# A change to a kernel

A Trainium2 kernel in raw Bass. Each change is traced through the code before it is run; then its result is given, and at the end why.

## The inputs

From the reference program:

~~~python
D_MODEL = 1024
BATCH = 1
SEQ = 256
DEPTH = 2
DEC_BATCH = 1
DEC_SEQ = 64
PAST_LEN = 512
CHUNK = 64
POOL_WINDOWS = (2, 4, 8, 16)
N_POOL_GROUPS = len(POOL_WINDOWS)
POOL_GW = D_MODEL // N_POOL_GROUPS
POOL_BUF = max(POOL_WINDOWS) - 1
WINDOW = 128
N_BACK = WINDOW // CHUNK
HEAD_DIM = 64
N_HEADS = D_MODEL // HEAD_DIM
N_KV_HEADS = 4
GROUP = N_HEADS // N_KV_HEADS
D_FF = 7 * D_MODEL // 2
N_EXPERTS = 8
TOP_K = 2
PLE_DIM = 256
EPS = 1e-6
N_A = DEPTH // 2
N_B = DEPTH - N_A
N_DENSE = (DEPTH + 1) // 2
N_MOE = DEPTH // 2
NEG = -1e30
kernel_name = 'yoco_pool_swa_sink_stream_step'
_drawn_inputs = setup_inputs
def setup_inputs(seed: int = 0) -> dict:
    key = jax.random.key(seed)
    ks = iter(jax.random.split(key, 40))
    f32 = jnp.float32
    def nrm(shape, scale=1.0):
        return jax.random.normal(next(ks), shape, f32) * scale
    kv_buf = _kv_buf_len()
    kvw = N_KV_HEADS * HEAD_DIM
    qw = N_HEADS * HEAD_DIM
    return {
        'x_prompt': nrm((BATCH, SEQ, D_MODEL)),
        'x_sample': nrm((DEC_BATCH, DEC_SEQ, D_MODEL)),
        'state_pool': nrm((N_A, DEC_BATCH, POOL_BUF, D_MODEL)),
        'cache_k': nrm((DEC_BATCH, kv_buf, N_KV_HEADS, HEAD_DIM)),
        'cache_v': nrm((DEC_BATCH, kv_buf, N_KV_HEADS, HEAD_DIM)),
        'p_prompt': nrm((DEPTH, BATCH, SEQ, PLE_DIM)),
        'p_sample': nrm((DEPTH, DEC_BATCH, DEC_SEQ, PLE_DIM)),
        'g_mix': 1.0 + nrm((DEPTH, D_MODEL), 0.05),
        'g_ffn': 1.0 + nrm((DEPTH, D_MODEL), 0.05),
        'g_ple': 1.0 + nrm((DEPTH, D_MODEL), 0.05),
        'g_kv': 1.0 + nrm((D_MODEL,), 0.05),
        'g_final': 1.0 + nrm((D_MODEL,), 0.05),
        'w_pool': nrm((N_A, N_POOL_GROUPS, POOL_GW, POOL_GW), POOL_GW ** -0.5),
        'pool_scale': 1.0 + nrm((N_A, D_MODEL), 0.1),
        'w_q': nrm((N_B, D_MODEL, qw), D_MODEL ** -0.5),
        'b_q': nrm((N_B, qw), 0.02),
        'w_k': nrm((D_MODEL, kvw), D_MODEL ** -0.5),
        'b_k': nrm((kvw,), 0.02),
        'w_v': nrm((D_MODEL, kvw), D_MODEL ** -0.5),
        'b_v': nrm((kvw,), 0.02),
        'w_o': nrm((N_B, qw, D_MODEL), qw ** -0.5),
        'sinks': nrm((N_B, N_HEADS), 0.5),
        'w1_dense': nrm((N_DENSE, D_MODEL, D_FF), D_MODEL ** -0.5),
        'w3_dense': nrm((N_DENSE, D_MODEL, D_FF), D_MODEL ** -0.5),
        'w2_dense': nrm((N_DENSE, D_FF, D_MODEL), D_FF ** -0.5),
        'w_router': nrm((N_MOE, D_MODEL, N_EXPERTS), D_MODEL ** -0.5),
        'b_router': nrm((N_MOE, N_EXPERTS), 0.01),
        'w1_moe': nrm((N_MOE, N_EXPERTS, D_MODEL, D_FF), D_MODEL ** -0.5),
        'w3_moe': nrm((N_MOE, N_EXPERTS, D_MODEL, D_FF), D_MODEL ** -0.5),
        'w2_moe': nrm((N_MOE, N_EXPERTS, D_FF, D_MODEL), D_FF ** -0.5),
        'w_ple_proj': nrm((DEPTH, PLE_DIM, D_MODEL), PLE_DIM ** -0.5),
        'w_ple_gate': nrm((DEPTH, D_MODEL, D_MODEL), D_MODEL ** -0.5),
    }
def setup_inputs(seed=0):
    import zlib
    import numpy as np
    out = dict(_drawn_inputs(seed))
    spreads = {}
    factors = {'g_ple': 2.957, 'b_q': 8.0, 'b_k': 3.053, 'sinks': 34.518, 'b_router': 4.858, 'b_v': 2.674}
    for name, (base, spread) in spreads.items():
        noise = np.random.default_rng([zlib.crc32(name.encode()), seed]).standard_normal(out[name].shape)
        drawn = base * np.exp(spread * noise) if base else spread * noise
        out[name] = __import__('jax').numpy.asarray(drawn.astype(out[name].dtype))
    for name, factor in factors.items():
        out[name] = (out[name] * factor).astype(out[name].dtype)
    return out
~~~

## The kernel

This version passes the check below. Parts that the changes do not touch are left out, as marked.

~~~python
import concourse.bass as bass
from concourse import mybir
from contextlib import ExitStack
F32 = mybir.dt.float32
F32R = mybir.dt.float32r
BF16 = mybir.dt.bfloat16
I32 = mybir.dt.int32
U32 = mybir.dt.uint32
ALU = mybir.AluOpType
ACT = mybir.ActivationFunctionType
AX = mybir.AxisListType
P = 128
D, TP, TS = 1024, 256, 64
T = TP + TS
KC = D // P
# ... lines 16 to 39 left out
SEQ = [("g", 0), ("u", 0)]
# ... lines 41 to 57 left out
def build(nc, A):
    ctx = ExitStack()
    with ctx:
# ... lines 61 to 64 left out
        PS = ctx.enter_context(nc.psum_tensor("PS", [P, 8, 512], F32))
        raw = sb("raw", [P, NRAW, UNIT])
        Sh, Sl = sb("Sh", [P, NSPL, UNIT], F32R), sb("Sl", [P, NSPL, UNIT], F32R)
        NA = 12 * T
        Ah, Al = sb("Ah", [P, NA], F32R), sb("Al", [P, NA], F32R)
# ... lines 70 to 110 left out
        y_dram = nc.dram_tensor("y_dram", (T + P, D), F32, kind="Internal").ap()
        rows_dram = nc.dram_tensor("rows_dram", (T, D), F32, kind="Internal").ap()
        cnt = sb("cnt", [1, 4])
        extra = sb("extra", [1, 1], I32)
        def view(t, a, n, k=None):
            v = t[:, a:a + n]
            return v if k is None else v.rearrange("p (k n) -> p k n", k=k)
        sq3 = view(sq, 0, KC * T, KC)
        Ah3, Al3 = view(Ah, 0, KC * T, KC), view(Al, 0, KC * T, KC)
        PA = (KC * T, 3072)
        xrows, hrows = view(G, 0, 3 * D, 3), view(G, 3 * D, 3 * D, 3)
        gB = view(G, 6 * D, D)
        steady, first = view(G, 7 * D, 4 * BAND, 4), view(G, 7 * D + 4 * BAND, 4 * BAND, 4)
        tail, head = view(G, 7 * D + 8 * BAND, 4 * TS, 4), view(G, 7 * D + 8 * BAND + 4 * TS, 16)
        ssq, std3, rs = view(st, 16, 3), view(st, 19, 3), view(st, 22, 3)
        sg, gmt = view(sq, 0, 2 * T, 2), view(sq, 2 * T, 2 * T, 2)
        rstd2 = rstd[:, None, :].broadcast_to([P, 2, T])
        def operand(a, s, c):
            return view(a, KC * T + T * c, T) if s == 3 and c < 3 else view(a, T * c, T)
        guT = view(G, 0, FC * T, FC)
        GUOFF = [2 * T * n for n in (5, 0, 1, 2, 5, 0, 2, 5)]
        sig, gtm, ep3s = view(G, 0, 2 * T, 2), view(G, 2 * T, 2 * T, 2), (view(G, 4 * T, KC * T, KC), sq3)
        xw, yrows = view(G, 4 * T, KC * T, KC), view(G, 12 * T, 3 * D, 3)
# ... lines 134 to 136 left out
        qT = view(G, 0, KC * T, KC)
        kTt = view(G, KC * T, 2 * NKEY, 2)
        vv = view(G, KC * T + 2 * NKEY, 1024, 4)
        pb0 = KC * T + 2 * NKEY + 1024
        pp = view(G, pb0, 4 * 384, 4)
        psm = view(G, pb0 + 4 * 384, 512, 2)
        vT = view(sq, 0, 2 * T, 2)
        pTr = view(sq, 0, 2048, 4)
        hrow = view(G, pb0, 3 * D, 3)
        xrow = view(G, FC * T - D, D)
        yrow = view(G, pb0 - 640, D)
        yback = view(G, FC * T - 4 * D, 3 * D, 3)
        sgm, gum = view(G, 0, 1024, 2), view(G, 1024, 1024, 2)
        yout = hT[:, :, :].rearrange("p k t -> p (k t)")[:, 0:1024]
        xgh, xgl = view(Ah, 0, KC * P, KC), view(Al, 0, KC * P, KC)
        gth, gtl = view(Ah, 1024, 1024, 8), view(Al, 1024, 1024, 8)
# ... lines 153 to 167 left out
        h_ready, hh_ready, hl_ready = sem("h_ready"), sem("hh_ready"), sem("hl_ready")
# ... lines 169 to 179 left out
        hrow_done, hrow_ready = sem("hrow_done"), sem("hrow_ready")
        ixs_ready, ixn_ready, empty_ready = sem("ixs_ready"), sem("ixn_ready"), sem("empty_ready")
        rows_stored, xrow_loaded, ix_ready, sn_ready, fetch_begun = sem("rows_stored"), sem("xrow_loaded"), sem("ix_ready"), sem("sn_ready"), sem("fetch_begun")
        msilu_done, gum_ready, t_done, th_ready, tl_ready = (sem(n) for n in ("msilu_done", "gum_ready", "t_done", "th_ready", "tl_ready"))
        P_ready, gath_done, xh_ready, xl_ready, slots_done, gs_ready = (sem(n) for n in (
            "P_ready", "gath_done", "xh_ready", "xl_ready", "slots_done", "gs_ready"))
# ... lines 186 to 193 left out
        def _(sp):
            def load(q, src, r=0):
                if q >= NRAW:
                    sp.wait_ge(lo_ready, r * NRAW + (q - NRAW + 1))
                if not isinstance(r, int):
                    sp.sem_inc(slots_freed, 1)
# ... lines 200 to 280 left out
        def _(pool):
# ... lines 282 to 300 left out
                                        pattern=[[1, BAND]], channel_multiplier=-1))
                if g == 0:
                    pool.wait_ge(inv_ready, 1)
                    pool.affine_select(out=head, in_=inv[:, :], compare_op=ALU.is_ge, fill=0.0, base=0,
                                       pattern=[[1, 16]], channel_multiplier=-1).then_inc(head_ready, 1)
            pool.iota(iota[:, :], pattern=[[1, T]], base=0, channel_multiplier=0,
                      allow_small_or_imprecise_dtypes=True).then_inc(consts, 1)
            pool.iota(slot[:, :], pattern=[[0, 1]], base=0, channel_multiplier=1,
                      allow_small_or_imprecise_dtypes=True).then_inc(consts, 1)
            pool.iota(tg[:, :, 0], pattern=[[0, 3]], base=0, channel_multiplier=1,
                      allow_small_or_imprecise_dtypes=True).then_inc(consts, 1)
            pool.iota(tg[:, :, 1], pattern=[[P, 3]], base=-T, channel_multiplier=0,
                      allow_small_or_imprecise_dtypes=True).then_inc(consts, 1)
            pool.wait_ge(consts, 4)
            pool.affine_select(out=tri[:, :], in_=ones[:, :], compare_op=ALU.is_gt, fill=0.0, base=0,
                               pattern=[[1, P]], channel_multiplier=-1).then_inc(consts, 1)
            pool.memset(rt[:, 2, 2:4], -1.0).then_inc(consts, 1)
            pool.memset(onesb[:, :], 1.0).then_inc(consts, 1)
            pool.wait_ge(consts, 11)
            pool.tensor_copy(trib[:, :], tri[:, :]).then_inc(consts, 1)
            pool.wait_ge(consts, 12)
            pool.memset(lg[:, :, :], 0.0).then_inc(consts, 1)
            pool.wait_ge(hrows_ready, 3)
            pool.dma_start(A["pool_prompt"], hrows[P - HIST:P, 1, :]).then_inc(pool_stored, 16)
            pool.dma_start(A["pool_sample"], hrows[TS - HIST:TS, 2, :]).then_inc(pool_stored, 16)
            pool.wait_ge(unit_done, Q_PROJ + 1)
            pool.memset(xrow, 0.0).then_inc(consts, 1)
            pool.wait_ge(consts, NCONST + 2)
            for t in range(4):
                r = TS if t == 2 else P
                a = P * t - (P - TS if t == 3 else 0)
# ... lines 332 to 338 stand in the diff
            pool.wait_ge(rpart_ready, 1)
            pool.tensor_tensor(rrest[:, :], rsc[:, :], tg[:, :, 5], ALU.subtract).then_inc(rpart_ready, 1)
            pool.wait_ge(rpart_ready, 2)
            pool.tensor_copy(tg[:, :, 6], rrest[:, :]).then_inc(rpart_ready, 1)
            pool.wait_ge(rpart_ready, 3)
            pool.tensor_tensor(tg[:, :, 7], rrest[:, :], tg[:, :, 6], ALU.subtract).then_inc(rpart_ready, 1)
            pool.wait_ge(rows_stored, 96)
            pool.wait_ge(y_summed, 64)
            gather_rows(1)
            pool.wait_ge(gate_ready, 1)
            pool.tensor_copy(gpart[:, :, :, 0], gate[:, :, :]).then_inc(gpart_ready, 1)
            pool.wait_ge(gpart_ready, 1)
            pool.tensor_tensor(grest[:, :, :], gate[:, :, :], gpart[:, :, :, 0], ALU.subtract).then_inc(gpart_ready, 1)
            pool.wait_ge(gpart_ready, 2)
            pool.tensor_copy(gpart[:, :, :, 1], grest[:, :, :]).then_inc(gpart_ready, 1)
            pool.wait_ge(gpart_ready, 3)
            pool.tensor_tensor(gpart[:, :, :, 2], grest[:, :, :], gpart[:, :, :, 1], ALU.subtract).then_inc(gpart_ready, 1)
            pool.wait_ge(routed, 1)
            m = pool.value_load(extra[0:1, 0:1], min_val=0, max_val=2)
            with pool.Fori(0, m * NE + (NE - 1)) as i:
                pool.wait_ge(gath_done, i * 2 + 2)
                gather_rows(i + 2)
                pool.wait_ge(ixs_ready, i + 1)
                pool.wait_ge(y_ready, i * 2 + 4)
                pool.sem_inc(fetch_begun, 1)
                pool.indirect_dma_start(y_dram, bass.IndirectOffsetOnAxis(ixs[:, 0:1], 0), yrow, None,
                                        compute_op=ALU.add).then_inc(y_summed, 16)
            end = m * (NE * RND) + (NE - 1) * RND
            q = Q_MOE + NU + 3
            pool.wait_ge(lo_ready, end * NRAW + q)
            for half in range(2):
# ... lines 370 to 375 left out
        def _(act):
            act.sem_inc(sq_ready, KC)
            act.sem_inc(std_ready, 1)
            act.sem_inc(silu_done, 2)
            act.sem_inc(y_ready, 2)
            def hi(q, r=0):
# ... lines 382 to 384 left out
                for o in (0, UNIT // 2):
                    nc.scalar.activation(Sh[:, q % NSPL, o:o + UNIT // 2], raw[:, q % NRAW, o:o + UNIT // 2], ACT.Copy).then_inc(hi_ready, 1)
# ... lines 387 to 401 left out
            def weighted(g, k, c0, c1):
                out = hT if k == 4 else xw
                for c in range(c0, c1):
                    act.wait_ge(x_ready, KC * (k - 1) + c + 1)
                    nc.scalar.activation(out[:, c, :], xT[:, c, :], ACT.Copy, scale=vec[:, g, c:c + 1]).then_inc(h_ready, 1)
            def high_g(s, g, k, c0=0, c1=KC):
                for c in range(c0, c1):
                    act.wait_ge(x_ready, KC * (k - 1) + (c | (k == 1)) + 1)
                    nc.scalar.activation(operand(Ah, s, c), xT[:, c, :], ACT.Copy, scale=vec[:, g, c:c + 1]).then_inc(hh_ready, 1)
# ... lines 411 to 419 left out
            for c in range(KC):
                act.wait_ge(band_done, c + 1)
                nc.scalar.activation(Ah3[:, c, :], PS[:, c, 0:T], ACT.Copy).then_inc(hh_ready, 1)
# ... lines 423 to 434 left out
            def high_gu(d, src):
                o = GUOFF[d]
                nc.scalar.activation(view(Ah, o, 2 * T), src, ACT.Copy).then_inc(gh_ready, 1)
# ... lines 438 to 465 left out
            nc.scalar.activation(view(Ah, PA[0], 2 * T), pT[:, :], ACT.Copy).then_inc(ph_ready, 1)
            def embedding(layer, q, n):
# ... lines 468 to 472 left out
                nc.scalar.activation(ep3s[layer][:, c, :], PS[:, EBANK[n] if layer else c, 0:T], ACT.Copy).then_inc(eple_ready, 1)
            def gate_phase(layer, k, s, g, q, r, ahead):
# ... lines 475 to 499 left out
                if layer:
# ... lines 501 to 504 left out
                    for t in range(3):
                        r = TS if t == 2 else P
                        act.wait_ge(hrow_done, 7 + t)
                        nc.scalar.activation(yrows[0:r, t, 0:512], PS[0:r, t, :], ACT.Copy, scale=rsc[0:r, t:t + 1]).then_inc(yfirst_ready, 1)
# ... lines 509 to 534 left out
            nc.scalar.activation(view(Ah, PA[1], 2 * T), pT[:, :], ACT.Copy).then_inc(ph_ready, 1)
# ... lines 536 to 555 left out
            def high_o(j):
                act.wait_ge(pv_done, j + 1)
                nc.scalar.activation(Ah3[:, j, :], PS[:, PVBANK[j % 2], 0:T], ACT.Copy).then_inc(oh_ready, 1)
# ... lines 559 to 565 left out
            for j in range(KC):
                if 1 <= j < KC - 1:
                    exps(j + 1)
                for n in range(2):
                    act.wait_ge(pT_done, 2 * j + n + 1)
                    nc.scalar.activation(pTr[:, 2 * (j % 2) + n, :], PS[:, 5 + n, :], ACT.Copy).then_inc(pT_ready, 1)
                if j:
                    high_o(j - 1)
            high_o(KC - 1)
            hi(Q_O + 2)
            table(ACT.Sqrt)
            hi(Q_O + 3)
            def row_copy(t, half):
                r, o = TS if t == 2 else P, 512 * half
                act.wait_ge(hrow_done, 3 * half + t + 1)
                nc.scalar.activation(hrow[0:r, t, o:o + 512], PS[0:r, RBANK[t], :], ACT.Copy).then_inc(hrow_ready, 1)
            for u in range(4):
                for c in (2 * u, 2 * u + 1):
                    squares(4, c, c + 1)
                    weighted(G_FFN1, 4, c, c + 1)
                    if c == 6:
                        for t in range(3):
                            row_copy(t, 0)
                if u < 2:
                    hi(Q_O + u + 4)
            act.wait_ge(part_logits, 1)
            nc.scalar.activation(std[:, :], PS[:, 7, 0:T], ACT.Copy).then_inc(part_moved, 1)
            row_copy(0, 1)
            root_columns(4)
            row_copy(1, 1)
            row_copy(2, 1)
            table(ACT.Exp)
            act.wait_ge(top_ready, 1)
            nc.scalar.activation(rt[:, :, 1], rt[:, :, 0], ACT.Exp).then_inc(gexp_ready, 1)
# ... lines 600 to 606 stand in the diff
            high_x(0, 1)
            high_x(1, 2)
            embedding(1, Q_EMB, KC - 1)
            hi(Q_O + 7)
            act.wait_ge(routed, 1)
            m = act.value_load(extra[0:1, 0:1], min_val=0, max_val=2)
            def turn(at, last):
                def high_t(b):
                    act.wait_ge(t_done, at(NBK) + (b + 1))
                    nc.scalar.activation(view(Ah, 1024 + 512 * (b % 2), 512), PS[:, 0, :], ACT.Copy).then_inc(th_ready, 1)
                for n in range(NU):
                    kind, b = SEQ[n // 2]
                    if n % 2 and kind == "g":
                        if b == 0:
                            act.wait_ge(gs_ready, at(1) + 1)
                        act.wait_ge(unit_done, at(NU) + (Q_MOE + n + 1))
                        nc.scalar.activation(sgm[:, b % 2, :], PS[:, 2 + 2 * (b % 2), :], ACT.Silu, scale=gs[:, 1:2]).then_inc(msilu_done, 1)
                    if n % 2 == 0 and kind == "u" and b:
                        high_t(b - 1)
                    if n == NU - 4:
                        if not last:
                            high_x(0, at(2) + 3)
                            high_x(1, at(2) + 4)
                        high_t(NBK - 1)
                    if n == NU - 1:
                        if not last:
                            act.wait_ge(unit_done, at(NU) + (Q_MOE + NU))
                            act.wait_ge(y_summed, at(16) + 64)
                        for hf in range(2):
                            if last:
                                if hf:
                                    act.wait_ge(unit_done, at(NU) + (Q_MOE + NU))
                                else:
                                    act.wait_ge(yhalf_done, 1)
                                nc.scalar.activation(yout[:, 512 * hf:512 * hf + 512], PS[:, 6 + hf, :], ACT.Copy, scale=gs[:, 0:1]).then_inc(yh_ready, 1)
                            else:
                                nc.scalar.activation(yrow[:, 512 * hf:512 * hf + 512], PS[:, 6 + hf, :], ACT.Copy,
                                                     scale=gs[:, 0:1]).then_inc(y_ready, 1)
                    if not last or n < NU - 1:
                        hi(Q_MOE + n + NSPL, at(RND))
# ... lines 647 to 652 left out
        def _(pe):
# ... lines 654 to 683 left out
            pe.sem_inc(stat_done, 1)
# ... lines 685 to 723 left out
            def chunk_by_chunk(q, banks, s, left=None):
                w = [tuple(unit(q + n, KC)) for n in range(len(banks))]
                for k in range(KC):
                    pe.wait_ge(hl_ready, KC * s + k + 1)
                    for (wh, wl), bank in zip(w, banks):
                        for f in range(2):
                            last = mm3(PS[:, bank + f, 0:T], wh[:, k, P * f:P * f + P], wl[:, k, P * f:P * f + P], operand(Ah, s, k), operand(Al, s, k),
# ... lines 731 to 763 left out
            def down_unit(d, r=0):
# ... lines 765 to 767 left out
                gh, gl = view(Ah, o, 2 * T, 2), view(Al, o, 2 * T, 2)
# ... lines 769 to 780 left out
            def embed(layer, q, ns):
                wh, wl = unit(q, 2)
                pe.wait_ge(pl_ready, layer + 1)
                pAh, pAl = (view(x, PA[layer], 2 * T, 2) for x in (Ah, Al))
                for n in ns:
# ... lines 786 to 789 left out
                    elif n < 3:
                        pe.wait_ge(h_ready, KC)
# ... lines 792 to 798 left out
            def gate_phase(layer, k, s, q, r):
# ... lines 800 to 810 left out
                                           kk == 0, kk == KC - 1, skip_group_check=True)
                                if f == 0 and kk == KC - 1:
                                    done.then_inc(half_done, 1)
                        done.then_inc(unit_done, 1)
                        continue
                    for f in range(2):
                        c = 2 * u + f
                        if c == 2 + layer:
                            pe.wait_ge(eple_ready, KC * layer + order.index(7) + 1)
                            if layer:
                                norm(k)
                        if c == 7:
                            pe.wait_ge(std_ready, k + 1)
                        pe.wait_ge(eple_ready, KC * layer + order.index(c) + 1)
                        dense(PS[:, c, 0:T], wh, wl, f, Ah3, Al3, (hl_ready, KC * s),
                              k if c == 2 and not layer else None).then_inc(unit_done if f else half_done, 1)
                if layer:
                    def turned(t, c, bank):
                        r = TS if t == 2 else P
                        return nc.tensor.transpose(PS[0:r, bank, P * (c % 4):P * (c % 4) + P], xw[:, c, P * t:P * t + r], ident[:, :])
                    def columns(c, start):
                        for t in range(3):
                            r = TS if t == 2 else P
                            last = mm(PS[0:r, STATB[k + 1], t:t + 1], squared(k + 1)[:, c, P * t:P * t + r], ones[:, 0:1], start and t == 0, not start,
                                      skip_group_check=True)
                        return last
                    pe.wait_ge(h_ready, KC + 4)
                    for t in range(3):
                        for c in range(4):
                            last = turned(t, c, t)
                        last.then_inc(hrow_done, 1)
# ... lines 842 to 854 stand in the diff
            pe.wait_ge(gsc_ready, KC)
            norm(3)
            def scores(j):
                a, b0 = j // 4, 2 * (j % 2)
                def part(b, half, c0, cols, q0, keys):
                    o = 64 * b
                    return mm(PS[64 * half:64 * half + 64, b0 + b, c0:c0 + cols], qT[o:o + 64, j, q0:q0 + 64],
                              kTt[o:o + 64, a, keys:keys + cols], True, True, skip_group_check=True)
                def sample(b, half):
                    o = 64 * b
                    return mm(PS[o:o + 64, b0 + half, 384:480], qT[o:o + 64, j, TP:T],
                              kTt[o:o + 64, a, TP + 96 * half:TP + 96 * half + 96], True, True, skip_group_check=True)
                sample(0, 1)
                sample(1, 0).then_inc(crossed, 1)
                for b in range(2):
                    part(b, b, 64 * b, 192, P + 64 * b, 64 * b)
                for b in range(2):
                    part(b, b, 256, 64 + 64 * b, 64 * b, 0)
                for b in range(2):
                    sample(b, b)
                pe.wait_ge(crossed, j + 1)
                for b in range(2):
                    part(b, 1 - b, 64 - 64 * b, 192, 2 * P - 64 - 64 * b, 64 - 64 * b)
                for b in range(2):
                    last = part(b, 1 - b, 256, P - 64 * b, 64 - 64 * b, 0)
                last.then_inc(score_done, 1)
            for u in range(4):
                if u == 3:
                    pe.wait_ge(cache_loaded, 32)
                    pe.wait_ge(masked, 1)
                    scores(0)
# ... lines 886 to 958 left out
            def row_blocks(c):
                for t in range(3):
                    r, q = TS if t == 2 else P, c % 4
                    last = nc.tensor.transpose(PS[0:r, RBANK[t], P * q:P * q + P], hT[:, c, P * t:P * t + r], ident[:, :])
                    if q == 3:
                        last.then_inc(hrow_done, 1)
# ... lines 965 to 972 left out
            for u in range(1, 4):
# ... lines 974 to 976 left out
                for f in range(2):
                    dense(PS[:, 2 * (u % 2) + f, 0:T], wh, wl, f, Ah3, Al3, (ol_ready, 0)).then_inc(unit_done if f else half_done, 1)
                    if u == 3 and f == 0:
                        pe.wait_ge(h_ready, 4)
# ... lines 981 to 983 left out
            pe.wait_ge(h_ready, KC - 1)
# ... lines 985 to 989 left out
            pe.wait_ge(h_ready, KC)
# ... lines 991 to 1000 left out
                    w = trib if i == t else onesb
                    last = mm(PS[:, 1, 8 * t:8 * t + 8], w[:, :], sel[:, i, :], i == 0, i == min(t, 2))
            last.then_inc(pos_done, 1)
            def gather(count):
                pe.wait_ge(xrow_loaded, count * 16)
                for hf in range(2):
                    for c in range(4):
                        last = nc.tensor.transpose(PS[:, 1 + 3 * hf, P * c:P * c + P], xrow[:, 512 * hf + P * c:512 * hf + P * c + P], ident[:, :])
                    last.then_inc(gath_done, 1)
            def slot_info():
                for t in range(3):
                    last = mm(PS[:, 1, 0:8], Pm[:, t, :], tg[:, t, :], t == 0, t == 2)
                last.then_inc(slots_done, 1)
            embed(1, Q_EMB, range(2, 3))
            pe.wait_ge(number_ready, 1)
            for t in range(3):
                last = mm(PS[:, 1, 0:2], Pm[:, t, :], tg[:, t, 0:2], t == 0, t == 2)
            last.then_inc(number_done, 1)
            embed(1, Q_EMB, range(3, KC - 1))
            pe.wait_ge(rpart_ready, 4)
            pe.wait_ge(P_ready, 1)
            slot_info()
            pe.wait_ge(eple_ready, KC + 4)
            pe.wait_ge(sn_ready, 1)
            gather(1)
            embed(1, Q_EMB, range(KC - 1, KC))
            pe.wait_ge(routed, 1)
            m = pe.value_load(extra[0:1, 0:1], min_val=0, max_val=2)
            def turn(at, last):
                def up(kind, b, h):
                    n = POS[kind, b] + h
# ... lines 1032 to 1043 stand in the diff
                def transposes(b):
                    pe.wait_ge(gum_ready, at(NBK) + (b + 2))
                    pe.wait_ge(tl_ready, at(NBK) + (b + 1))
                    for q in range(4):
                        done = nc.tensor.transpose(PS[:, 0, P * q:P * q + P], gum[:, b % 2, P * q:P * q + P], ident[:, :])
                    done.then_inc(t_done, 1)
                def down(b, h):
                    if h == 0:
                        pe.wait_ge(tl_ready, at(NBK) + (b + 2))
                    if b == 0 and h == 0:
                        pe.wait_ge(y_ready, at(2) + 2)
                    wh, wl = unit(Q_MOE + POS["d", b] + h, 2, at(RND))
                    if last and b == NBK - 1 and h == 1:
                        for hf in range(2):
                            for f in range(2):
                                j = 4 * (b % 2) + 2 * h + f
                                done = mm3(PS[:, 6 + hf, :], gth[:, j, :], gtl[:, j, :], wh[:, f, 512 * hf:512 * hf + 512], wl[:, f, 512 * hf:512 * hf + 512],
                                           False, f == 1)
                            done.then_inc(unit_done if hf else yhalf_done, 1)
                        return
                    for f in range(2):
                        if POS["d", b] + h == NU - 4 and f == 1:
                            transposes(NBK - 1)
                        for hf in range(2):
                            j = 4 * (b % 2) + 2 * h + f
                            done = mm3(PS[:, 6 + hf, :], gth[:, j, :], gtl[:, j, :], wh[:, f, 512 * hf:512 * hf + 512], wl[:, f, 512 * hf:512 * hf + 512],
                                       b == 0 and h == 0 and f == 0, b == NBK - 1 and h == 1 and f == 1)
                    done.then_inc(unit_done, 1)
                def earlier(c):
                    if c == 0:
                        pe.wait_ge(y_back, 48)
# ... lines 1075 to 1080 left out
                for kind, b in SEQ:
                    if kind == "u" and b:
                        transposes(b - 1)
                    if POS[kind, b] == NU - 4 and not last:
                        gather(at(1) + 2)
                    for h in range(2):
                        n = POS[kind, b] + h
                        if n == NSLOT and not last:
                            pe.wait_ge(P_ready, at(1) + 2)
# ... lines 1090 to 1092 left out
                        if kind == "d":
                            down(b, h)
                        else:
                            up(kind, b, h)
# ... lines 1097 to 1109 left out
        def _(v):
# ... lines 1111 to 1122 left out
            def low(out, x, high, done):
                return nc.vector.tensor_tensor(out, x, high.bitcast(F32), ALU.subtract).then_inc(done, 1)
# ... lines 1125 to 1127 left out
            def low_g(s, g, c):
                v.wait_ge(hh_ready, KC * s + c + 1)
                nc.vector.scalar_tensor_tensor(out=operand(Al, s, c), in0=xT[:, c, :], scalar=vec[:, g, c:c + 1], in1=operand(Ah, s, c).bitcast(F32),
# ... lines 1131 to 1144 left out
            v.sem_inc(gu_ready, 2)
            v.sem_inc(tl_ready, 1)
            v.sem_inc(gum_ready, 1)
# ... lines 1148 to 1173 left out
            for c in range(KC):
                v.wait_ge(hh_ready, c + 1)
                low(Al3[:, c, :], PS[:, c, 0:T], Ah3[:, c, :], hl_ready)
# ... lines 1177 to 1213 left out
            def six_units(i, at, j0=0):
                for j in range(j0, 6):
                    if j % 2:
                        glu_dense(i, j // 2, at(j // 2))
# ... lines 1218 to 1222 left out
            six_units(0, j0=1, at=lambda b: view(G, 2 * T * b, 2 * T, 2))
            with v.Fori(1, 4) as i:
                six_units(i, lambda b: G[:, bass.ds(i * (6 * T) + 2 * T * b, 2 * T)].rearrange("p (k n) -> p k n", k=2))
            def low_gu(d, src):
                low(view(Al, GUOFF[d], 2 * T), src, view(Ah, GUOFF[d], 2 * T), gl_ready)
# ... lines 1228 to 1246 left out
            low(view(Al, PA[0], 2 * T), pT[:, :], view(Ah, PA[0], 2 * T), pl_ready)
# ... lines 1248 to 1252 left out
                nc.vector.tensor_tensor(xT[:, c, :], xT[:, c, :], PS[:, (c + 4) % 8, 0:T], ALU.add).then_inc(x_ready, 1)
                if c:
                    low_g(2, G_PLE0, c - 1)
            low_g(2, G_PLE0, KC - 1)
            def gate_phase(layer, k, s, g, q, r, ahead):
                if ahead:
                    lo(q + 2, r)
                tree(k)
                lo(q + 3, r)
                norm(k)
                def gate_normed(c):
                    if c % 2:
                        v.wait_ge(unit_done, r * NRAW + (q + 2 + c // 2))
                    else:
                        v.wait_ge(half_done, 12 * layer + c // 2 + 1)
                    nc.vector.tensor_tensor(sig[:, c % 2, :], PS[:, c, 0:T], rstd[:, :], ALU.mult).then_inc(gsc_ready, 1)
                def gated(d):
                    v.wait_ge(eple_ready, KC * layer + ORDS[layer].index(d) + 1)
                    v.wait_ge(sig_ready, KC * layer + d + 1)
                    link(nc.vector.tensor_tensor(gtm[:, d % 2, :], sig[:, d % 2, :], ep3s[layer][:, d, :], ALU.mult))
                    nc.vector.tensor_tensor(xT[:, d, :], xT[:, d, :], gtm[:, d % 2, :], ALU.add).then_inc(x_ready, 1)
                if layer:
                    gate_normed(0)
                    for c in range(1, 5):
                        gate_normed(c)
                        gated(c - 1)
                    gate_normed(5)
                    gated(4)
                    gated(5)
                    for c in (1, 2, 3):
                        added(k + 1, c)
                    gate_normed(6)
                    added(k + 1, 4)
                    gated(6)
                    added(k + 1, 5)
                    added(k + 1, 6)
                    gate_normed(7)
                    gated(7)
                    return
                gate_normed(0)
                gate_normed(1)
                gated(0)
                gate_normed(2)
                gated(1)
                lo(q + 4, r)
                gate_normed(3)
                gated(2)
                gate_normed(4)
                gated(3)
                lo(q + 5, r)
                low_g(3, G_KV, 0)
                gate_normed(5)
                gated(4)
                low_g(3, G_KV, 1)
                gated(5)
                lo(q + 6, r)
                low_g(3, G_KV, 2)
                gate_normed(6)
                gated(6)
                gate_normed(7)
                gated(7)
            gate_phase(0, 2, 2, G_PLE0, Q_PROJ, 0, True)
            for c in range(3, KC):
                low_g(3, G_KV, c)
            tree(3)
            lo(Q_GATE + 6)
            for c in range(KC):
                low_g(4, G_MIX1, c)
            norm(3)
            lo(Q_K + 3)
            for a in range(2):
                nc.vector.tensor_tensor(hT[:, 2 * a:2 * a + 2, :], PS[:, 2 * a:2 * a + 2, 0:T], rstd2, ALU.mult).then_inc(kvs_ready, 1)
            def low_p1():
                v.wait_ge(ph_ready, 2)
                low(view(Al, PA[1], 2 * T), pT[:, :], view(Ah, PA[1], 2 * T), pl_ready)
# ... lines 1328 to 1371 left out
            def low_o(j):
                v.wait_ge(oh_ready, j + 1)
                low(Al3[:, j, :], PS[:, PVBANK[j % 2], 0:T], Ah3[:, j, :], ol_ready)
# ... lines 1375 to 1403 left out
            v.sem_inc(rs_ready, 1)
            v.wait_ge(consts, NCONST + 2)
            v.wait_ge(lg_done, 1)
            for t in range(3):
                r = TS if t == 2 else P
                last = nc.vector.scalar_tensor_tensor(out=lg[0:r, t, :], in0=PS[0:r, 7, NE * t:NE * t + NE], scalar=rsc[0:r, t:t + 1],
                                                      in1=br[0:r, :], op0=ALU.mult, op1=ALU.add)
            link(last)
            for t in range(3):
                last = nc.vector.max(top[:, t, :], lg[:, t, :])
            link(last)
            for t in range(3):
                last = nc.vector.max_index(topi[:, t, :], top[:, t, :], lg[:, t, :])
            link(last)
            nc.vector.tensor_tensor(rt[:, :, 0], top[:, :, 1], top[:, :, 0], ALU.subtract).then_inc(top_ready, 1)
            nc.vector.tensor_copy(rt[:, 0:2, 2:4], topi[:, 0:2, 0:2])
            link(nc.vector.tensor_copy(rt[0:TS, 2, 2:4], topi[0:TS, 2, 0:2]))
            numbers = iota[:, None, 0:NE].broadcast_to([P, 3, NE])
            def column(c):
                return rt[:, :, c:c + 1].broadcast_to([P, 3, NE])
            nc.vector.tensor_tensor(gate[:, :, :], numbers, column(2), ALU.is_equal)
            link(nc.vector.tensor_tensor(oh[:, :, :], numbers, column(3), ALU.is_equal))
            nc.vector.tensor_tensor(sel[:, :, :], gate[:, :, :], oh[:, :, :], ALU.add).then_inc(sel_ready, 1)
            v.wait_ge(pos_done, 1)
            nc.vector.scalar_tensor_tensor(out=posm[:, :, :], in0=PS[:, 1, 0:24].rearrange("p (t e) -> p t e", t=3), scalar=1.0,
                                           in1=sel[:, :, :], op0=ALU.add, op1=ALU.mult).then_inc(stepped, 1)
            most = nc.vector.reduce_max(cnt[0:1, 0:1], PS[0:1, 1, 24:32], AX.X)
            def one_hots(e, steps):
                v.wait_ge(stepped, steps)
                for t in range(3):
                    nc.vector.tensor_scalar(Pm[:, t, :], iota[:, 1:P + 1], posm[:, t, bass.ds(e, 1)], None, ALU.is_equal)
                nc.vector.tensor_copy(tg[:, :, 2:5], gpart[:, :, bass.ds(e, 1), :]).then_inc(P_ready, 1)
# ... lines 1436 to 1443 stand in the diff
                nc.vector.reduce_sum(sn[:, 1:3], PS[:, 1, 2:8].rearrange("p (a b) -> p a b", a=2), AX.X).then_inc(sn_ready, 1)
                v.wait_ge(sn_ready, count)
                nc.vector.tensor_scalar(ix[:, :], sn[:, 0:1], float(T), float(T - 1), ALU.add, ALU.min).then_inc(ix_ready, 1)
            def place_slots(count):
                nc.vector.scalar_tensor_tensor(out=empty[:, :], in0=sn[:, 0:1], scalar=0.0, in1=slot[:, :],
                                               op0=ALU.is_ge, op1=ALU.mult).then_inc(empty_ready, 1)
                v.wait_ge(empty_ready, count)
                nc.vector.scalar_tensor_tensor(out=ixn[:, :], in0=sn[:, 0:1], scalar=float(T), in1=empty[:, :],
                                               op0=ALU.add, op1=ALU.add).then_inc(ixn_ready, 1)
            def use_gates(count):
                nc.vector.tensor_copy(gs[:, :], sn[:, 1:3]).then_inc(gs_ready, 1)
            v.wait_ge(stepped, 1)
            for t in range(3):
                last = nc.vector.tensor_scalar(Pm[:, t, :], iota[:, 1:P + 1], posm[:, t, 0:1], None, ALU.is_equal)
            last.then_inc(number_ready, 1)
            link(most)
            v.wait_ge(number_done, 1)
            nc.vector.reduce_sum(sn[:, 0:1], PS[:, 1, 0:2], AX.X).then_inc(number_taken, 1)
            v.wait_ge(number_taken, 1)
            nc.vector.tensor_scalar(ix[:, :], sn[:, 0:1], float(T), float(T - 1), ALU.add, ALU.min).then_inc(ix_ready, 1)
            v.wait_ge(gexp_ready, 1)
            link(nc.vector.tensor_scalar(rt[:, :, 0], rt[:, :, 1], 1.0, None, ALU.add))
            link(nc.vector.reciprocal(rt[:, :, 0], rt[:, :, 0]))
            link(nc.vector.tensor_tensor(rt[:, :, 0], rt[:, :, 0], rsc[:, :], ALU.mult))
            link(nc.vector.tensor_tensor(rt[:, :, 1], rt[:, :, 1], rt[:, :, 0], ALU.mult))
            nc.vector.tensor_tensor(gate[:, :, :], gate[:, :, :], column(0), ALU.mult)
            link(nc.vector.tensor_tensor(oh[:, :, :], oh[:, :, :], column(1), ALU.mult))
            nc.vector.tensor_tensor(gate[:, :, :], gate[:, :, :], oh[:, :, :], ALU.add).then_inc(gate_ready, 1)
            nc.vector.tensor_scalar(cnt[0:1, 1:2], cnt[0:1, 0:1], float(P), None, ALU.is_gt)
            link(nc.vector.tensor_scalar(cnt[0:1, 2:3], cnt[0:1, 0:1], float(2 * P), None, ALU.is_gt))
            link(nc.vector.tensor_tensor(cnt[0:1, 3:4], cnt[0:1, 1:2], cnt[0:1, 2:3], ALU.add))
            nc.vector.tensor_copy(extra[0:1, 0:1], cnt[0:1, 3:4]).then_inc(routed, 1)
            v.wait_ge(gpart_ready, 4)
            nc.vector.tensor_copy(tg[:, :, 2:5], gpart[:, :, 0:1, :]).then_inc(P_ready, 1)
            v.wait_ge(P_ready, 1)
            nc.vector.tensor_scalar(posm[:, :, 0:1], posm[:, :, 0:1], float(-P), None, ALU.add).then_inc(stepped, 1)
            v.wait_ge(slots_done, 1)
# ... lines 1481 to 1490 stand in the diff
            def turn(at, last, following=None):
                def low_t(b):
                    v.wait_ge(th_ready, at(NBK) + (b + 1))
                    o = 1024 + 512 * (b % 2)
                    low(view(Al, o, 512), PS[:, 0, :], view(Ah, o, 512), tl_ready)
                for n in range(NU):
                    kind, b = SEQ[n // 2]
                    if n % 2 and kind == "u":
                        v.wait_ge(msilu_done, at(NBK) + (b + 1))
                        v.wait_ge(unit_done, at(NU) + (Q_MOE + n + 1))
                        nc.vector.tensor_tensor(gum[:, b % 2, :], sgm[:, b % 2, :], PS[:, 3 + 2 * (b % 2), :], ALU.mult).then_inc(gum_ready, 1)
                    if n % 2 == 0 and kind == "u" and b:
                        low_t(b - 1)
                    if last:
                        if n == 0:
                            nc.vector.tensor_scalar(PT[:, :], iota[:, :], -float(T), sn[:, 0:1], ALU.add, ALU.is_equal).then_inc(PT_ready, 1)
                        if n % 2 == 0 and 0 <= n - NBACK < 2 * KC:
                            c = (n - NBACK) // 2
                            v.wait_ge(yT_done, c + 1)
                            nc.vector.tensor_tensor(xT[:, c, :], xT[:, c, :], PS[:, 1, 0:T], ALU.add).then_inc(y_added, 1)
                    else:
                        if n == NU // 2:
                            one_hots(following, at(1) + 2)
                        if n == NSLOT - 1:
                            v.wait_ge(ixn_ready, at(1) + 1)
                            v.wait_ge(y_summed, at(16) + 64)
                            nc.vector.tensor_copy(ixs[:, :], ixn[:, :]).then_inc(ixs_ready, 1)
                        if n == NSLOT + 1:
                            take_slots(at(1) + 2)
                        if n == NSLOT + 2:
                            place_slots(at(1) + 2)
                    if n == NU - 4:
                        if not last:
                            low_x(0, at(2) + 3)
                            low_x(1, at(2) + 4)
                        low_t(NBK - 1)
                    if n == NU - 1 and not last:
                        v.wait_ge(y_ready, at(2) + 4)
                        use_gates(at(1) + 2)
                    if not last or n < NU - 1:
                        lo(Q_MOE + n + NSPL, at(RND))
# ... lines 1532 to 1546 left out
            v.sem_inc(rs_ready, 1)
            for t in range(3):
                r = TS if t == 2 else P
                v.wait_ge(hrow_done, 10 + t)
                nc.vector.tensor_scalar(yrows[0:r, t, 512:D], PS[0:r, 3 + t, :], rsc[0:r, t:t + 1], None, ALU.mult).then_inc(ysecond_ready, 1)
def kernel(**inputs):
# ... lines 1553 to 1579 left out
    for n in range(NU):
        kind, b = SEQ[n // 2]
        h = n % 2
        if kind == "d":
            o = 512 * b + 256 * h
            moe[:, n] = rows(a["w2_moe"][0][:, o:o + 256].reshape(NE * 256, D), NE)
        else:
            w = a["w1_moe" if kind == "g" else "w3_moe"][0][:, 512 * h:512 * h + 512, 512 * b:512 * b + 512]
# ... lines 1588 to 1611 left out
    for name, x in ins.items():
        arrays["in_" + name] = np.ascontiguousarray(x)
        A[name] = nc.dram_tensor("in_" + name, x.shape, mybir.dt.from_np(x.dtype), kind="ExternalInput").ap()
    for name, shape in outs.items():
        A[name] = nc.dram_tensor("out_" + name, shape, F32, kind="ExternalOutput").ap()
# ... lines 1617 to 1625 left out
~~~

## The check

Each version is built for the chip and then run in the instruction-level simulator with its race detector on. The run must end, and the outputs must be finite and agree with the reference within bounds. A version can fail by a data race, a semaphore race, a deadlock, NaN or inf, wrong values, a read of memory that it has not written, or a refusal by the build. The simulator fills memory that was never written with NaN and refuses most reads of bytes that still belong to an earlier tile.

## Change 1, to the kernel above

~~~diff
--- before.py
+++ after.py
@@ -332,7 +332,6 @@
                 pool.dma_start(y_dram[a:a + r, :], xrow[0:r, :]).then_inc(y_summed, 16)
             def gather_rows(count):
                 pool.wait_ge(ix_ready, count)
-                pool.sem_inc(fetch_begun, 1)
                 pool.indirect_dma_start(xrow, None, rows_dram, bass.IndirectOffsetOnAxis(ix[:, 0:1], 0)).then_inc(xrow_loaded, 16)
             pool.wait_ge(rs_ready, 1)
             pool.tensor_copy(tg[:, :, 5], rsc[:, :]).then_inc(rpart_ready, 1)
@@ -600,7 +599,8 @@
             table(ACT.Silu)
             def high_x(hf, count):
                 act.wait_ge(gath_done, count)
-                nc.scalar.activation(view(Ah, 512 * hf, 512), PS[:, 1 + 3 * hf, :], ACT.Copy).then_inc(xh_ready, 1)
+                for o in (0, 256):
+                    nc.scalar.activation(view(Ah, 512 * hf + o, 256), PS[:, 1 + 3 * hf, o:o + 256], ACT.Copy).then_inc(xh_ready, 1)
             hi(Q_O + 6)
             for n in range(KC - 1):
                 embedding(1, Q_EMB, n)
@@ -842,13 +842,15 @@
                     pe.wait_ge(gsc_ready, KC * 2 - 1)
                     pe.wait_ge(sum_ready, k + 1)
                     columns(0, True)
+                    pe.wait_ge(h_ready, KC + 7)
+                    for t in range(3):
+                        for c in range(4, 7):
+                            turned(t, c, 3 + t)
                     pe.wait_ge(sq_ready, KC * (k + 2))
                     columns(KC - 1, False).then_inc(stat_done, 1)
                     pe.wait_ge(h_ready, KC + 8)
                     for t in range(3):
-                        for c in range(4, KC):
-                            last = turned(t, c, 3 + t)
-                        last.then_inc(hrow_done, 1)
+                        turned(t, KC - 1, 3 + t).then_inc(hrow_done, 1)
             gate_phase(0, 2, 2, Q_PROJ, 0)
             pe.wait_ge(gsc_ready, 4)
             chunk_by_chunk(Q_K, (0, 2), 3, kv_left)
@@ -1032,12 +1034,12 @@
                     bank = 2 + 2 * (b % 2) + (kind == "u")
                     if kind == "u" and b == 0:
                         pe.wait_ge(eple_ready, 2 * KC)
-                    if kind == "g" and b == 0:
-                        pe.wait_ge(xl_ready, at(2) + (h + 1))
                     if kind == "g" and b != 1 and h == 0:
                         pe.wait_ge(gum_ready, at(NBK) + (b + 1 if b == 0 else b))
                     wh, wl = unit(Q_MOE + n, 4, at(RND))
                     for k in range(4):
+                        if kind == "g" and b == 0 and k % 2 == 0:
+                            pe.wait_ge(xl_ready, at(4) + (2 * h + k // 2 + 1))
                         done = mm3(PS[:, bank, :], xgh[:, 4 * h + k, :], xgl[:, 4 * h + k, :], wh[:, k, :], wl[:, k, :],
                                    h == 0 and k == 0, h == 1 and k == 3)
                     done.then_inc(unit_done, 1)
@@ -1436,8 +1438,9 @@
                 v.wait_ge(P_ready, steps)
                 nc.vector.tensor_scalar(posm[:, :, bass.ds(e, 1)], posm[:, :, bass.ds(e, 1)], float(-P), None, ALU.add).then_inc(stepped, 1)
             def low_x(hf, count):
-                v.wait_ge(xh_ready, count)
-                low(view(Al, 512 * hf, 512), PS[:, 1 + 3 * hf, :], view(Ah, 512 * hf, 512), xl_ready)
+                for o in (0, 256):
+                    v.wait_ge(xh_ready, 2 * count - 1 + o // 256)
+                    low(view(Al, 512 * hf + o, 256), PS[:, 1 + 3 * hf, o:o + 256], view(Ah, 512 * hf + o, 256), xl_ready)
             def take_slots(count):
                 v.wait_ge(slots_done, count)
                 nc.vector.reduce_sum(sn[:, 0:1], PS[:, 1, 0:2], AX.X)
@@ -1481,10 +1484,10 @@
             nc.vector.reduce_sum(sn[:, 1:3], PS[:, 1, 2:8].rearrange("p (a b) -> p a b", a=2), AX.X).then_inc(sn_ready, 1)
             v.wait_ge(sn_ready, 1)
             lo(Q_O + 6)
+            low_x(0, 1)
+            low_x(1, 2)
             place_slots(1)
             use_gates(1)
-            low_x(0, 1)
-            low_x(1, 2)
             lo(Q_O + 7)
             v.wait_ge(routed, 1)
             m = v.value_load(extra[0:1, 0:1], min_val=0, max_val=2)
~~~

### Trace

1. The hunks, in order.
- H1 (Pool, `gather_rows`): drops `pool.sem_inc(fetch_begun, 1)` before the indirect gather into `xrow`. Touches `fetch_begun`.
- H2 (ScalarE, `high_x`): one 512-column copy from PSUM bank `1 + 3*hf` into `Ah` becomes two of 256 columns. `xh_ready` rises 2 per call.
- H3 (TensorE, `gate_phase` layer 1): transposes of `xw` chunks 4..6 into banks 3, 4, 5 move ahead of the second `columns`, behind `h_ready >= 15`. Chunk 7 follows `h_ready >= 16` and carries `hrow_done`.
- H4 (TensorE, `up`): the `xl_ready` wait moves into the k loop, value `at(4) + 2h + k//2 + 1`.
- H5 (VectorE, `low_x`): two 256-column subtractions, each behind `xh_ready >= 2*count - 1 + o//256`. `xl_ready` rises 2 per call.
- H6 (VectorE prologue): `low_x(0,1)` and `low_x(1,2)` move ahead of `place_slots(1)` and `use_gates(1)`.

2. H1. Does a wait on `fetch_begun` starve? The printed increments were one per gather and one per scatter; now one per scatter remains. No printed line waits on `fetch_begun`; any waiter is in the lines left out, so this question stays open and no verdict rests on it. The gather keeps `pool.wait_ge(ix_ready, count)` and still signals `xrow_loaded`.

3. Counts of H2 and H5. The first call pair:
- `high_x(0,1)` writes `Ah[0:256]` (`xh_ready` 1) and `Ah[256:512]` (2).
- `high_x(1,2)` writes `Ah[512:768]` (3) and `Ah[768:1024]` (4).
- `low_x(0,1)` waits for 1, then 2; `low_x(1,2)` waits for 3, then 4.

In trip i the counts are 2i+3 and 2i+4, so the waits are 4i+5, 4i+6, 4i+7, 4i+8. ScalarE has raised 4 + 4i before that trip and adds four: trip 0 gives 5..8, trip 3 gives 17..20, trip 6 (the last non-final trip for m = 0) gives 29..32. Each wait names exactly the copy whose `Ah` range the subtraction reads, so the SBUF side is ordered.

4. H4 counts. `xgh` is `view(Ah, 0, 1024, 8)`, so chunk `4h + k` is columns `128*(4h+k)` onward. For trip i:
- h=0, k=0: waits 4i+1, reads columns 0:256 over k=0,1.
- h=0, k=2: waits 4i+2, columns 256:512.
- h=1, k=0: waits 4i+3, columns 512:768.
- h=1, k=2: waits 4i+4, columns 768:1024.

VectorE raises `xl_ready` 4 in the prologue and 4 per non-final trip, which matches, with `at(4)` read as 4i by its other uses (its definition is left out). Each `low` also follows its `high`, so `Ah` is covered through the same chain. These reads are ordered.

5. PSUM side of H2 with H5. Who reads bank 1 at which time? `gather` transposes fill `PS[:, 1, 0:512]` on all 128 partitions and raise `gath_done`. ScalarE waits `gath_done >= 1`, issues copy A of `PS[:, 1, 0:256]`, and directly after it copy B of `PS[:, 1, 256:512]`, with no wait between them. VectorE runs `v.wait_ge(xh_ready, 1)`, which A's completion satisfies, then `low(..., PS[:, 1, 0:256], ...)`. At that moment B is the next ScalarE instruction and is reading bank 1. Does any line order VectorE's first read against B? The only wait in front of it is for value 1, and B produces value 2. B itself waits on nothing from VectorE. H6 leaves `v.wait_ge(sn_ready, 1)` and `lo(Q_O + 6)` in front; the first concerns VectorE's own earlier op, and the body of `lo` is left out, but ScalarE issues `hi(Q_O + 6)` before `high_x` and `hi(Q_O + 7)` after it, so a wait for unit `Q_O + 6` does not reach B. The two reads are unordered, in one bank, on all four quadrants.

The Trainium skill, "PSUM — Partial Sum Buffer", states that two different engines accessing one bank and quadrant at once collide, ScalarE read with VectorE read included, and also at disjoint columns; the hardware raises an error and readers get wrong data. Its rule is to guard by bank, not by address. Before the change VectorE waited for the single whole-bank copy, so ScalarE had left the bank. Now the overlap is the very pipelining the split creates. The same holds for bank 4: VectorE waits for 3 and reads `PS[:, 4, 0:256]` while ScalarE's fourth copy reads `PS[:, 4, 256:512]`. It recurs in every non-final trip at `n == NU - 4`. This is a PSUM bank conflict, present in the semaphore graph on every schedule.

6. Later writers of banks 1 and 4. Does TensorE overwrite bank 4 before VectorE finishes? `up("g", 1, 0)` writes bank `2 + 2*1 = 4`, and comes after `up("g", 0, 1)` at k=2, which waits 4i+4, the last `low` of bank 4. The first up matmuls write bank 2, not a bank being read. Bank 1 is next written after that same wait. Closed by `pe.wait_ge(xl_ready, at(4) + ...)`.

7. H6. `place_slots` and `use_gates` read `sn`, written before `v.wait_ge(sn_ready, 1)`, which still precedes both. Could VectorE blocking in `low_x` form a cycle? `high_x` needs `gath_done`, which needs `sn_ready`, `eple_ready >= 12` and `xrow_loaded`; none needs `gs_ready` or `ixn_ready`. ScalarE waits on `gs_ready` only inside `turn`, after `high_x`. No cycle arises from the printed lines.

8. H3. `weighted` with k ≠ 4 writes `xw[:, c]` and raises `h_ready` from 8 upward, consistent with `KC + 4` for chunks 0..3; so 15 covers chunks 4..6 and 16 covers chunk 7. Banks 3, 4, 5 held gate chunks read by `gate_normed(3..5)`; `pe.wait_ge(gsc_ready, KC * 2 - 1)` = 15 covers `gate_normed(6)` of layer 1 and all earlier ones. `columns` writes bank `STATB[k + 1]`, whose value is left out, so a clash with banks 3..5 cannot be tested. `hrow_done` still rises three times, to 10, 11, 12, on the last transpose of each bank; the same skill page says matmuls complete in program order, so each increment covers chunks 4..6 too. Whether ScalarE produces `h_ready` 15 without needing the later `stat_done` lies in omitted lines; chunk 6 needs `gated(6)`, which VectorE issues before `gate_normed(7)`. Nothing printed fails here.

9. Weighing. The build has nothing new to refuse: operands are 256-column slices of the same tensors and engines. The counts of `xh_ready`, `xl_ready` and `hrow_done` agree. The `fetch_begun` removal is undecided, since any waiter is unseen. The fault shown by printed lines is step 5: VectorE's read of `PS[:, 1, 0:256]` unordered against ScalarE's read of `PS[:, 1, 256:512]`, met in the MoE prologue before the first scatter. The forecast is a data race in the form of a PSUM bank conflict.

Verdict before the run: it fails with a data race (chance of passing: 14 in 100).

### Result

The version failed with a data race.

~~~text
PsumBankConflict: PSUM bank conflict (core 0): DVE READ(PS) and the earlier Activation READ(PS) both use PSUM bank 1, partitions 0-31, and nothing orders them: the earlier instruction is Activation instruction #372 and engine DVE is only synchronized with Activation instructions through #371.
Prior Instruction I-1884 : ACT Activation out=[dt.float32r@s_Ah_set+256:[[3840, 128], [1, 256]]] in=[dt.float32@PS_set+768:[[4096, 128], [1, 256]], 0, 1, 0] func=ActivationFunctionType.Copy  update:S[xh_ready]++1
Current Instruction I-8310 : DVE TensorTensor wait:S[xh_ready]>=1 out=[dt.float32r@s_Al_set:[[3840, 128], [1, 256]]] in=[dt.float32@PS_set+512:[[4096, 128], [1, 256]], dt.float32@s_Ah_set:[[3840, 128], [1, 256]]] op=AluOpType.subtract  update:S[xl_ready]++1
~~~

## Trying a fix

Step 5 of the trace found this: the DVE read at `PS_set+512`, behind `xh_ready>=1`, is `low_x(0, 1)`'s first half; Activation #372, I-1884 at `PS_set+768`, is `high_x`'s second copy of bank 1. DVE is synchronized only through #371. Both halves must wait for `2 * count`, in either bank.

~~~diff
--- before.py
+++ after.py
@@ -1439,6 +1439,6 @@
                 nc.vector.tensor_scalar(posm[:, :, bass.ds(e, 1)], posm[:, :, bass.ds(e, 1)], float(-P), None, ALU.add).then_inc(stepped, 1)
             def low_x(hf, count):
+                v.wait_ge(xh_ready, 2 * count)
                 for o in (0, 256):
-                    v.wait_ge(xh_ready, 2 * count - 1 + o // 256)
                     low(view(Al, 512 * hf + o, 256), PS[:, 1 + 3 * hf, o:o + 256], view(Ah, 512 * hf + o, 256), xl_ready)
             def take_slots(count):
~~~

The prologue waits become 2 and 4, those of trip i become 4i+6 and 4i+8; each lies behind both ScalarE reads of its bank. ScalarE needs nothing from these subtractions to raise them, so no cycle appears, and `xl_ready` still rises four times. The split and the earlier transposes stay. What remains is unseen: any left-out waiter on `fetch_begun`, and `STATB[k + 1]` beside the moved transposes, which run after the failing point. Passing is the likelier outcome. Chance of passing: 77 in 100.

The patched version passed the check.

The run confirms that no conflict remains with VectorE behind both copies of a bank, and bears out 2 and 4 as the prologue's waits; the version was not run on a chip. The patch cures the fault. It gives up the overlap of VectorE's first subtraction with ScalarE's second copy of that bank; the 256-column pieces and per-piece `xl_ready` waits stay. The doubts over a `fetch_begun` waiter and `STATB` were about left-out lines; no hunk was tested alone.

## Why change 1 failed

The deciding rule is in the Trainium skill, "PSUM — Partial Sum Buffer": two engines on one bank and quadrant at once collide, read against read and at disjoint columns too. Before the change `v.wait_ge(xh_ready, count)` followed a single whole-bank copy, so ScalarE had left the bank.

A chip would be harmed too: that page reports error status 1004 for overlapping accesses and wrong data for colliding readers (this kernel was not run on a chip).

The trace in hindsight. Step 5 decided it, and its reasoning on `lo(Q_O + 6)` held. Steps 4, 5, 6 and 8 rested on left-out lines: `at`, the body of `lo`, the later writers of banks 1 and 4 (`EBANK`, `SEQ`), and `STATB`. The patched version keeps the `up` waits, the reordered prologue and the early transposes, so those doubts close for the simulator. It also keeps the dropped `fetch_begun` increment and ran to its end, so the doubt of step 2 closes there too: no waiter starved. The conflict named on bank 4 and in the loop trips was not reached by the failing run; the patched version orders those reads as well.

To carry over. When one engine's read of a PSUM bank is split into pieces that each signal, check that every access by another engine to the same bank and quadrant, read or write, is ordered against each piece, even where its columns are disjoint from the piece still in flight.
